# A change to a kernel

A Trainium2 kernel in raw Bass. Each change is traced through the code before it is run; then its result is given, and at the end why.

## The inputs

From the reference program:

~~~python
D_MODEL = 2048
BATCH = 1
SEQ = 256
DEPTH = 1
CTX_LEN = 256
GRID_W = 64
N_DIR = 2
D_MIX = D_MODEL
SSD_WIDTH = D_MIX // 2
GDN_WIDTH = D_MIX - SSD_WIDTH
SSD_HEAD_DIM = 64
SSD_HEADS = SSD_WIDTH // SSD_HEAD_DIM
SSD_GROUPS = 2
SSD_HEADS_PER_GROUP = SSD_HEADS // SSD_GROUPS
SSD_STATE = 128
SSD_CONV_DIM = SSD_WIDTH + 2 * SSD_GROUPS * SSD_STATE
GDN_HEAD_DIM = 128
GDN_HEADS = GDN_WIDTH // GDN_HEAD_DIM
GDN_CONV_DIM = 3 * GDN_WIDTH
CONV_K = 5
CHUNK = 128
EPS = 1e-6
OFF_XBC = D_MIX
OFF_DT = OFF_XBC + SSD_CONV_DIM
OFF_QKV = OFF_DT + N_DIR * SSD_HEADS
OFF_BETA = OFF_QKV + GDN_CONV_DIM
OFF_ALPHA = OFF_BETA + N_DIR * GDN_HEADS
IN_DIM = OFF_ALPHA + N_DIR * GDN_HEADS
DEPTH_2 = 2
ATTN_WIDTH = D_MODEL // 2
CONV_WIDTH = D_MODEL - ATTN_WIDTH
N_HEADS = 8
HEAD_DV = ATTN_WIDTH // N_HEADS
HEAD_DK = HEAD_DV // 2
N_CONV_GROUPS = 8
CONV_K_2 = 3
D_FF = 4 * D_MODEL
NUM_BUCKETS = 32
MAX_DISTANCE = 128
MAX_EXACT = NUM_BUCKETS // 2
Q_BLOCK = 128
NEG = -1e30
def setup_inputs(seed=0):
    out = dict(first_inputs(seed))
    for name, value in second_inputs(seed + 1).items():
        if name != "x":
            out[name + "_2"] = value
    return out
def setup_inputs(seed=0):
    import zlib
    import numpy as np
    out = dict(_drawn_inputs(seed))
    spreads = {}
    factors = {'conv_ssd_b': 4.064,
     'ssd_d': 2.739,
     'gdn_norm_w': 3.864,
     'q_norm_g_2': 7.083,
     'k_norm_g_2': 5.802,
     'lambda_q1_2': 2.673,
     'subln_g_2': 4.763}
    for name, (base, spread) in spreads.items():
        noise = np.random.default_rng([zlib.crc32(name.encode()), seed]).standard_normal(out[name].shape)
        drawn = base * np.exp(spread * noise) if base else spread * noise
        out[name] = jnp.asarray(drawn.astype(out[name].dtype))
    for name, factor in factors.items():
        out[name] = (out[name] * factor).astype(out[name].dtype)
    return out
~~~

## The kernel

This version passes the check below. Parts that the changes do not touch are left out, as marked.

~~~python
import math
import numpy as np
import concourse.bass as bass
from concourse import mybir
from contextlib import ExitStack
F32 = mybir.dt.float32
F32R = mybir.dt.float32r
ACT = mybir.ActivationFunctionType
ALU = mybir.AluOpType
AX = mybir.AxisListType
ds = bass.ds
P = 128
D = 2048
KT = D // P
L = 256
T = 512
C = T // P
ROW = 64
HG = 8
# ... lines 20 to 23 left out
BIG = 1e30
LEVELS = 7
PACKED = 5
B32 = 32
HEADS = 8
DK = 64
BUCKETS = 32
LAYERS = 2
LOG_EXP = "natural_log_exp_and_others"
FQ = 4
N_GATE = 16
U_ADA = 0
U_SMALL = 48 - N_GATE
U_GDN = U_SMALL + 1
U_BC = U_GDN + 4 * HG
U_SSD = U_BC + 4
U_WOUT = U_SSD + 2 * TS
U_LAYER = U_WOUT + KT
N_IN2 = 6 * HEADS
N_LAYER = N_IN2 + KT + 2 * FQ * KT
N_SEQ = U_LAYER + LAYERS * N_LAYER
N_UNITS = N_SEQ + N_GATE
RAW = 4
SUMS_AT = 10
SKEW = 48
SPL = 2
# ... lines 50 to 57 stand in the diff
CONST.update({"tri": KEEP, "pos": KEEP + 2 * P, "neg": KEEP + 4 * P, "level": LEVEL, "blk32": LEVEL + 2 * PACKED * 32,
              "minus": LEVEL + 2 * PACKED * 32 + P})
N_CONST = LEVEL + 2 * PACKED * 32 + 3 * P
# ... lines 61 to 72 left out
FILL_X = (None, (1, 9, 11), (1, 13, 15), (2, 1, 3), (2, 5, 7), (2, 10, 12), (3, 0, 2))
FILL_U = (None, ((1, 11, 13),), ((1, 15, KT), (2, 0, 1)), ((2, 3, 5),), ((2, 7, 10),), ((2, 12, KT),), ((3, 2, 3),))
# ... lines 75 to 85 left out
def constants():
    i, j = np.arange(P)[:, None], np.arange(P)[None, :]
    out = np.zeros((P, N_CONST), np.float32)
    def put(name, k, a):
        at = CONST[name] + k * P
        out[:, at:at + P] = a
    put("ident", 0, i == j)
    put("ones", 0, 1.0)
# ... lines 94 to 100 stand in the diff
        put("tri", d, le)
        put("pos", d, np.where(lt, 0.0, BIG))
        put("neg", d, np.where(le, 0.0, -BIG))
        for level in range(LEVELS):
# ... lines 105 to 107 left out
            if level < PACKED:
                at = CONST["level"] + d * PACKED * B32 + level * B32
                out[:, at:at + B32] = np.tile(((i == j) - 1.0 * off)[0:B32, 0:B32], (P // B32, 1))
# ... lines 111 to 126 left out
def stream_row(n):
    if not isinstance(n, int):
        return n + N_GATE
    if U_BC <= n < U_SSD:
        return U_BC + BC_ORDER[n - U_BC] + N_GATE
    if U_SSD < n < U_WOUT - 1:
        return n + (1 if (n - U_SSD) % 2 else -1) + N_GATE
    return ada_group(n // 4) * 4 + n % 4 if n < U_SMALL else n + N_GATE
class Unit:
    def __init__(self, c, i=0, groups=1):
        self.c, self.i, self.groups = c, i, groups
# ... lines 138 to 152 stand in the diff
    def __init__(self, eng, sem):
        self.eng, self.sem, self.base, self.n = eng, sem, 0, 0
    def begin(self, i, per, start=0):
        self.before, self.per = self.base + self.n, per
        self.base, self.n = i * per + (self.before - start * per), 0
    def end(self, turns):
# ... lines 159 to 164 left out
    def wait(self, at=None):
        self.eng.wait_ge(self.sem, self.base + self.n if at is None else at)
    def link(self, instruction):
        self.add(instruction)
        self.wait()
def build(nc, stream, x_dram, const_dram, bucket_dram, par_dram, rel_dram, out_dram, scratch):
    ctx = ExitStack()
    with ctx:
# ... lines 173 to 176 left out
        def put(name, cols, dt=F32, at=None):
            if at is None:
                at = top["at"]
                top["at"] = at + 4 * cols
            assert at + 4 * cols <= 4 * 53200, (name, at + 4 * cols - 4 * 53200)
            assert at % 32 == 0, (name, at)
            return nc.alloc_sbuf_tensor_at(name, [P, cols], dt, offset=ARENA0 + at)
        ARENA0 = nc.sbuf_base - 4 * 53200
        raw = [put(f"raw{r}", D) for r in range(RAW)]
        w_hi = [put(f"w_hi{s}", D, F32R) for s in range(SPL)]
        w_lo = [put(f"w_lo{s}", D, F32R) for s in range(SPL)]
# ... lines 188 to 190 left out
        cs = put("cs", 2 * KT)
        top["at"] += 4 * (P - SKEW - 2 * KT)
        X_RES = top["at"]
        x_res = put("x_res", KT * L)
        relb = put("relb", 16, at=4 * (RAW * D + 2 * SPL * D + P + 2 * KT * T))
# ... lines 196 to 208 left out
        scans = top["at"]
        xr = put("xr", KT * T)
        xsq = put("xsq", 2 * T)
# ... lines 212 to 219 stand in the diff
        tm = put("tm", C * P)
        gcum, gtot, gend, gexp, gdec = (put(n, C * 48) for n in ("gcum", "gtot", "gend", "gexp", "gdec"))
        gmul = put("gmul", 8)
        top["at"] = scans
        g_pad = [put(f"g_pad{j}", w) for j, w in enumerate((272, 528, 528))]
        g_acc = [put(f"g_acc{j}", w, at=X_RES + 4 * a) for j, (w, a) in enumerate(((264, 0), (520, 264), (520, 784), (264, 1304)))]
# ... lines 226 to 288 left out
        psum = [ctx.enter_context(nc.psum_tensor(f"bank{k}", [P, 512], F32)) for k in range(8)]
        def K(name, k=0, w=P):
            at = CONST[name] + k * P
            return keep[:, at:at + w] if at < KEEP else masks[:, at - KEEP:at - KEEP + w]
        def par(name, k=0, w=1):
            at = PAR[name][0]
            return pars[:, ds(at + k, w)] if not isinstance(k, int) else pars[:, at + k:at + k + w]
        IDENT, ONES = K("ident"), K("ones")
        EPS_C, QS_C, ONE_C, ZERO_C = (cols[:, k:k + 1] for k in range(4))
        raw_ready = [sem(f"raw_ready{r}") for r in range(RAW)]
# ... lines 299 to 305 stand in the diff
            dpre dexp tok_used aq_ready u32_set x32_mm x32_ready full_u uu_mm ut_ready nw_mm
            vn_mm vn_ready s_mm s_ready o_mm osq_ready oss o_rs head_done bc_ready b_turned
            bc_tok sx_pad sx_conv sx_ready sw_ready s_rows s_tok s_pre s_exp s_de_ready s_mc_ready st_mm h_ready
            y_mm z_ready scaled tile_done grp_sq grp_ss grp_rs y_hi y_ready gw_late acc_ready turned_ready flip_mm flip_read
# ... lines 310 to 320 stand in the diff
            dve.wait_ge(hi_ready, u.split)
            dve.tensor_tensor(w_lo[u.slot][:], raw[u.raw][:], w_hi[u.slot][:], ALU.subtract).then_inc(lo_ready, 1)
        def unit_mm(pe, u, hi, lo, n, comes=None, order=None, part=(0, KT)):
            if part[0] == 0:
                pe.wait_ge(lo_ready, u.split)
            acc = psum[u.bank][:, 0:n]
            first, final = (order[0], order[-1]) if order else (0, KT - 1)
            for k in (order or range(KT))[part[0]:part[1]]:
                if comes and k in comes[1]:
                    pe.wait_ge(comes[0], comes[1][k])
                wh, wl = (w[u.slot][:, k * P:(k + 1) * P] for w in (w_hi, w_lo))
                pe.matmul(acc, wh, lo[:, k, 0:n], start=(k == first), stop=False)
                pe.matmul(acc, wl, hi[:, k, 0:n], start=False, stop=False)
                last = pe.matmul(acc, wh, hi[:, k, 0:n], start=False, stop=(k == final))
            if part[1] == KT:
                last.then_inc(unit_done, 1)
        u_hi3, u_lo3 = (a[:].rearrange("p (k t) -> p k t", t=T) for a in (a_hi, a_lo))
# ... lines 338 to 344 left out
        def d3(ap, n):
            return ap.rearrange("p (a b) -> p a b", b=n)
# ... lines 347 to 357 left out
        def tiles(eng, g, per, body, own=None):
# ... lines 359 to 369 left out
        def pairs(eng, head, per=0, own=None):
# ... lines 371 to 377 left out
            if own:
                own.end(HEADS // 2 - 1)
        @block.sync
        def _(sp):
            def load(n, r):
# ... lines 383 to 411 stand in the diff
                            sp.dma_start(d3(x_res[:], L), x_dram[:, 0:L].rearrange("(k p) t -> p k t", p=P)).then_inc(S["x_loaded"], 16)
                        if n == U_LAYER + 7:
# ... lines 414 to 420 stand in the diff
                sp.dma_start(out_dram[q * 512:(q + 1) * 512, :].rearrange("(k p) t -> p k t", p=P),
                             d3(x_res[:, q * 4 * L:(q + 1) * 4 * L], L)).then_inc(S["out_done"], 16)
            sp.wait_ge(S["out_done"], 64)
            sp.wait_ge(S["rel_out"], 32)
        @block.gpsimd
        def _(pool):
# ... lines 427 to 439 stand in the diff
                last = pool.memset(g_pad[j][:], 0.0)
            last.then_inc(S["pads_set"], 1)
# ... lines 442 to 466 left out
            for e in range(2, 1 + 2 * LAYERS):
                pool.wait_ge(S["ss_mm"], e)
                own.add(pool.memset(n_acc[:], 0.0))
                ready, at = S["sx_upd"], (e - 1) * KT
                def squared(i):
                    pool.wait_ge(ready, i + (at + 1))
# ... lines 473 to 480 left out
                if e % 2 == 0:
                    l = e // 2 - 1
                    for q in range(FQ):
                        with pool.Fori(0, KT // 4) as i:
                            for j in range(4):
                                at = l * FQ * KT + q * KT + j + 1
                                pool.wait_ge(S["relu_ready"], i * 4 + at)
                                pool.wait_ge(S["mlp_ready"], i * 4 + at)
# ... lines 489 to 492 left out
        def _(pe):
            mm = pe.matmul
# ... lines 495 to 498 left out
            def turn(bank, tiles, at=0):
                for n, t in enumerate(tiles):
                    last = pe.transpose(psum[bank][:, at + n * P:at + (n + 1) * P], t, IDENT)
                return last
            def blocks(buf, d, n=4):
# ... lines 504 to 567 stand in the diff
            def head(i):
                def ahead(j, k0, k1):
                    unit_mm(pe, Unit(U_GDN + 4 + j, i), u_hi3, u_lo3, T if j in (1, 2) else L, part=(k0, k1))
                for d in range(2):
                    m = mm(psum[6 + d][:], row_of(32 + d * HG + i), rows[d][:], start=True, stop=True)
# ... lines 573 to 575 left out
                mm(psum[3][:, 0:L], ONES, g_X[:, T:T + L], start=True, stop=True).then_inc(S["g_ss"], 1)
# ... lines 577 to 628 left out
                for level in range(1, LEVELS):
                    m = within32(level) if level < PACKED else quarters32() if level == PACKED else halves64()
                    m.then_inc(S["x32_mm"], 1)
                    j, k0, k1 = FILL_X[level]
                    ahead(j, k0, k1 - 1)
                    if level == 2:
                        pe.wait_ge(S["aq_ready"], i + 1)
                        turn(2, kn).then_inc(S["nw_mm"], 1)
                        turn(3, [g_v[:, c * P:(c + 1) * P] for c in range(C)]).then_inc(S["nw_mm"], 1)
# ... lines 638 to 645 left out
                    j, k0, k1 = FILL_U[level][-1]
# ... lines 647 to 711 left out
            for t in range(TS):
# ... lines 713 to 737 left out
                for c in range(2):
                    o = [psum[7][e * 64:e * 64 + 64, c * P:(c + 1) * P] for e in range(2)]
                    for d in range(2):
                        b = (d * 2 + c) * 2
                        for e in range(2):
                            x = s_dt[:, (d * 2 + c) * P + e * 64:(d * 2 + c) * P + e * 64 + 64]
                            mm(o[e], x, s_M[:, (b + e) * P:(b + e + 1) * P], start=(c == 0 and d == 0), stop=False,
                               skip_group_check=True)
                        for e in range(2):
                            at = (d * 3 + ORDER[d].index(c) - 1) * P + e * 64
                            m = mm(o[e], s_H[:, at:at + 64], s_C[:, (b + e) * P:(b + e + 1) * P], start=False, stop=(d == 1),
                                   skip_group_check=True)
# ... lines 750 to 788 left out
            def first_normed(u, e):
                ready = (S["h_ready2"], {k: (e - 1) * KT + k + 1 for k in range(KT)})
# ... lines 791 to 795 left out
                for k in range(KT):
                    pe.wait_ge(S["x_sq"], k + 1)
                    mm(psum[2][:, 0:L], ONES, (n_sq, n_acc)[k % 2][:], start=(k == 0), stop=(k == KT - 1)
                       ).then_inc(S["x_sq_used" if k < KT - 1 else "ss_mm"], 1)
# ... lines 800 to 802 left out
            for l in range(LAYERS):
# ... lines 804 to 806 left out
                def turn_p(i, j):
                    pe.wait_ge(S["p_ready"], at(i, j))
                    turn(6, [b_s[:, L:L + P], b_s[:, 0:P], b_s[:, P:L]]).then_inc(S["pt_mm"], 1)
                def p_times_v(i, j):
# ... lines 811 to 813 left out
                    mm(psum[7][:, P:L], b_vt[:, P:L], b_pt[:, L:L + P], start=False, stop=True,
                       skip_group_check=True).then_inc(S["av_mm"], 1)
                def squares_sum(i, j):
                    pe.wait_ge(S["av_sq"], at(i, j))
                    mm(psum[7][:, L:2 * L], ONES, b_os[:], start=True, stop=True).then_inc(S["av_ss"], 1)
                def head(i, j):
# ... lines 820 to 832 left out
                    mm(psum[2][:], K("blk"), b_qs[:], start=True, stop=True).then_inc(S["qk_ss"], 1)
# ... lines 834 to 843 left out
                    turn(5, [b_v[:, 0:P], b_v[:, P:L]]).then_inc(S["vt_mm"], 1)
# ... lines 845 to 849 left out
                order = [k for k in range(KT - 1) if k != HEADS - 1] + [KT - 1, HEADS - 1]
# ... lines 851 to 856 left out
                for kind, q in MLP_ORDER:
                    if kind == "up":
                        hi, lo = h_hi3, h_lo3
                    else:
                        pe.wait_ge(S["mlp_ready"], (l * FQ + q + 1) * KT + 2)
# ... lines 862 to 873 left out
        def _(act):
            own = Chain(act, S["act_own"])
            f = act.activation
            def root(out, in_, tmp, scale, last, bias=None):
                own.link(f(tmp, in_, ACT.Ln, bias=EPS_C, scale=scale))
                f(out, tmp, ACT.Exp, bias=ZERO_C if bias is None else bias, scale=-0.5).then_inc(S[last], 1)
            act.dma_start(keep[:], const_dram[:, 0:KEEP]).then_inc(S["ld_par"], 16)
# ... lines 881 to 887 stand in the diff
                m = act.copy(rows4(g_pad[j][:, 2:PADW]), d3(bank[:, 0:L], ROW))
                if j:
# ... lines 890 to 896 stand in the diff
                m = f(d3(out[:, 0:L], ROW), rows4(g_acc[j][:, 0:264]), ACT.Silu)
                if j:
# ... lines 899 to 903 left out
            def head(i, more):
# ... lines 905 to 907 left out
                act.wait_ge(unit_done, z.n + 1)
# ... lines 909 to 922 left out
                for level in range(1, LEVELS):
# ... lines 924 to 929 left out
                    elif level == PACKED:
                        act.wait_ge(S["full_u"], i * 2 + 1)
                        for g in (2, 1, 0, 3):
                            m = act.copy(quarter(g_U, g, g % 2), d3(psum[6][g * B32:(g + 1) * B32, 0:P], B32))
                        m.then_inc(S["ut_ready"], 1)
                        act.wait_ge(S["full_u"], i * 2 + 2)
# ... lines 936 to 942 stand in the diff
                            half = d3(g_U[r, d * 512:d * 512 + 512], P)[:, :, 64 - d * 64:P - d * 64]
                            act.copy(half, d3(psum[6 + d][r, L:2 * L], 64)).then_inc(S["ut_ready"], 1)
                    if level == 2:
                        padded(u.ahead(4), 1)
                    if level in (3, 4):
                        out, kind, bank = ((g_ke, 2, 2), (g_vb, 1, 3))[level - 3]
# ... lines 949 to 955 left out
                for step in range(4):
                    for d in range(2):
                        act.wait_ge(S["vn_mm"], i * 8 + (2 * step + d + 1))
                        act.copy(g_vn[:, d * P:(d + 1) * P], psum[6 + d][:, 0:P]).then_inc(S["vn_ready"], 1)
# ... lines 960 to 966 left out
                if more:
                    own.link(silu(i, 1, 1))
# ... lines 969 to 971 left out
                act.preload_act_table_set(LOG_EXP)
                root(g_M[0][:, L:2 * L], psum[5][:, 0:L], g_M[0][:, 0:L], 1.0 / P, "o_rs")
# ... lines 974 to 986 stand in the diff
                    act.wait_ge(ld_x[k // 4], 16)
                if k >= 2:
                    act.wait_ge(S["sq0_used"], k - 1)
                f(xsq[:, (k % 2) * T:(k % 2 + 1) * T], xr[:, k * T:(k + 1) * T], ACT.Square).then_inc(S["sq0"], 1)
            act.wait_ge(S["rel_copy"], 1)
# ... lines 992 to 998 stand in the diff
                for v in range(2):
# ... lines 1000 to 1020 stand in the diff
            f(sm_e[:], sm_e[:], ACT.Ln, bias=ONE_C).then_inc(S["sm_soft"], 1)
            act.wait_ge(S["sm_mul"], 1)
# ... lines 1023 to 1032 stand in the diff
            f(gend[:], gend[:], ACT.Exp).then_inc(S["sm_exp"], 1)
# ... lines 1034 to 1040 stand in the diff
            squared()
            silu(0, 0, 2)
            act.preload_act_table_set(LOG_EXP)
# ... lines 1044 to 1047 left out
            def x_padded(u):
                act.wait_ge(unit_done, u.n + 1)
                bank = psum[u.bank]
                act.copy(rows4(s_pad[:, 2:PADW]), d3(bank[:, 0:L], ROW))
                act.copy(s_pad[:, PADW:PADW + L], bank[:, L:T]).then_inc(S["sx_pad"], 1)
# ... lines 1053 to 1059 left out
            def z_silu(i, t, u):
                act.wait_ge(unit_done, u.n + 1)
                f(x_res[:, ds(i * (2 * L) + t * L, L)], psum[u.bank][:, 0:L], ACT.Silu).then_inc(S["z_ready"], 1)
# ... lines 1063 to 1077 left out
            act.copy(s_cb[:], psum[4][:]).then_inc(S["bc_tok"], 1)
# ... lines 1079 to 1085 left out
            def y_high(q):
                act.copy(a_hi[:, q * 1024:(q + 1) * 1024], x_res[:, q * 1024:(q + 1) * 1024]).then_inc(S["y_hi"], 1)
# ... lines 1088 to 1108 left out
            def gate_load(i, j):
                row = i * 4 + (GATE_ROW + j)
# ... lines 1111 to 1114 left out
            act.wait_ge(S["scaled"], 1)
# ... lines 1116 to 1118 left out
            act.wait_ge(S["scaled"], 2)
# ... lines 1120 to 1153 left out
            for l in range(LAYERS):
# ... lines 1155 to 1168 left out
                def pt_copy(i, j):
                    act.wait_ge(S["pt_mm"], at(i, j))
                    act.copy(b_pt[:], psum[6][:, 0:3 * P]).then_inc(S["pt_ready"], 1)
                def conv_high(i, j):
                    act.wait_ge(S["conv_f32"], at(i, j))
                    act.copy(a_hi[:, ds(i * (2 * L) + (HEADS + j) * L, L)], b_co[:]).then_inc(S["conv_hi"], 1)
# ... lines 1175 to 1180 left out
                def av_hi(i, j):
                    act.wait_ge(S["attn_f32"], at(i, j))
                    act.copy(a_hi[:, ds(i * (2 * L) + j * L, L)], b_o[:]).then_inc(S["attn_hi"], 1)
                def head(i, j):
# ... lines 1185 to 1203 left out
                    act.copy(b_vt[:], psum[5][:, 0:L]).then_inc(S["vt_ready"], 1)
# ... lines 1205 to 1220 left out
                for kind, q in MLP_ORDER:
                    def turn_(i, j):
                        u = Unit(c + j, i)
                        if kind == "up":
# ... lines 1225 to 1228 left out
                            act.copy(a_hi[:, ds(tile, L)], hbuf[:, (2 + j % 2) * L:(3 + j % 2) * L]).then_inc(S["hi_relu"], 1)
# ... lines 1230 to 1236 left out
        def _(dve):
            own = Chain(dve, S["dve_own"])
            tt, ts, stt = dve.tensor_tensor, dve.tensor_scalar, dve.scalar_tensor_tensor
# ... lines 1240 to 1248 left out
                conv(g_pad[j], g_acc[j], 520 if j else 262,
                     lambda k: par("conv_gdn", i * TAPS + ((j * HG + h) * TAPS + k))).then_inc(S["conv_done"], 1)
            def conv_bc(i, h, j):
# ... lines 1252 to 1259 stand in the diff
                for k in range(KT):
                    dve.wait_ge(S["sq0"], k + 1)
                    sq = xsq[:, (k % 2) * T:(k % 2 + 1) * T]
                    if k:
                        dve.wait_ge(S["sq0_used"], k)
                        tt(rs1[:], rs1[:], sq, ALU.add).then_inc(S["sq0_used"], 1)
                    else:
                        dve.tensor_copy(rs1[:], sq).then_inc(S["sq0_used"], 1)
            def coefs(p):
                dve.wait_ge(S["ada_cols"], 2 * p + 1)
                x = slice(32 + 8 * p, 40 + 8 * p)
                tt(d3(mods[:, x], 2), d3(psum[3][:, x], 2), bc(par("b_ada", 16 + 4 * p, 4), 2), ALU.add).then_inc(S["coef_set"], 1)
                dve.wait_ge(S["coef_set"], p + 1)
                own.link(stt(d3(coef[:, 8 * p:8 * p + 8], 2), d3(mods[:, x], 2), 1.0, bc(par("pre", 4 * p, 4), 2),
                             ALU.add, ALU.mult))
            def shifts(p):
                dve.wait_ge(S["ada_cols"], 2 * p + 2)
                x = slice(8 * p, 8 * p + 8)
                tt(d3(mods[:, x], 2), d3(psum[5][:, x], 2), bc(par("b_ada", 4 * p, 4), 2), ALU.add).then_inc(S["shift_set"], 1)
                dve.wait_ge(S["shift_set"], p + 1)
            def scaled(k):
                for v in range(2):
                    x = xr[:, k * T + v * L:k * T + (v + 1) * L]
                    m = stt(x, x, coef[:, 2 * k + v:2 * k + v + 1], rs1[:, v * L:(v + 1) * L], ALU.mult, ALU.mult)
                m.then_inc(S["u_f32"], 1)
            def low(k):
                dve.wait_ge(S["u_hi"], k + 1)
                for v in range(2):
# ... lines 1288 to 1322 stand in the diff
            for d in range(2):
# ... lines 1324 to 1332 stand in the diff
            def head_cols(kind, k=0):
                return wk_g[:].rearrange("p (h k d c) -> p h k d c", k=len(KINDS_G), d=2, c=C)[:, :, kind]
            def by_head(a):
                return a.rearrange("p c (d h) -> p h d c", d=2)
            def tile_cols(kind, d):
                return wk_s[:].rearrange("p (t k d c a) -> p t k d c a", k=len(KINDS_S), d=2, c=C, a=2)[:, :, kind, d]
# ... lines 1339 to 1354 left out
            tt(sel2[:], IDENT[:, 0:HALF], IDENT[:, HALF:P], ALU.add).then_inc(S["row_ready"], 1)
            dve.wait_ge(S["row_hi"], 2)
            for d in range(2):
                tt(rows[d][HALF:P, :], psum[6 + d][HALF:P, :], rows[d][HALF:P, :], ALU.subtract).then_inc(S["row_ready"], 1)
# ... lines 1359 to 1361 left out
            def head(i, more):
# ... lines 1363 to 1376 left out
                tt(g_k[:], g_k[:], g_M[0][:, 0:T], ALU.mult).then_inc(S["kn_ready"], 1)
# ... lines 1378 to 1414 left out
                for level in range(1, LEVELS):
                    dve.wait_ge(S["x32_mm"], i * 6 + level)
                    if level < PACKED:
                        tt(packed(g_X32), packed(psum[4][:, 0:8 * B32]), packed_mask(level), ALU.mult).then_inc(S["x32_ready"], 1)
                    else:
                        k, w = ((0, P), (L, L))[level - PACKED]
                        tt(g_X32[:, 0:w], psum[4][:, k:k + w], K("minus", 0, w), ALU.mult).then_inc(S["x32_ready"], 1)
# ... lines 1422 to 1462 left out
                split_dve(dve, u.ahead(8))
                dve.wait_ge(S["o_rs"], i + 1)
                own.link(stt(g_vn[:], psum[4][:, 0:L], par("gdn_norm"), g_M[0][:, L:2 * L], ALU.mult, ALU.mult))
                z = x_res[:, ds(i * L + HG * L, L)]
                tt(z, z, g_vn[:], ALU.mult).then_inc(S["head_done"], 1)
# ... lines 1468 to 1473 stand in the diff
                head(i, i < HG - 1)
            leave(dve, 1)
# ... lines 1476 to 1478 left out
            def group_scaled(g):
# ... lines 1480 to 1483 left out
                m.then_inc(S["scaled"], 1)
            def y_low(q, n):
                dve.wait_ge(S["y_hi"], n)
                x = slice(q * 1024, (q + 1) * 1024)
                tt(a_lo[:, x], x_res[:, x], a_hi[:, x], ALU.subtract).then_inc(S["y_ready"], 1)
            conv_tile(0, 0)
            dve.wait_ge(S["bc_tok"], 1)
            for g in range(2):
                def tile(i, t, more):
# ... lines 1493 to 1544 left out
                    tt(z, z, s_y[:], ALU.mult).then_inc(S["tile_done"], 1)
# ... lines 1546 to 1555 left out
            dve.tensor_reduce(small[:, 16:20], d3(b_s[:, 0:4 * DK], DK), AX.X, ALU.add).then_inc(S["lam_d"], 1)
# ... lines 1557 to 1560 left out
            with dve.Fori(0, KT // 4) as i:
                own.begin(i, 12)
                for j in range(4):
                    dve.wait_ge(gate_in[j % 2], i * 32 + 16 * (j // 2 + 1))
                    acc = gate_acc[:, ds(i * 512, 512)]
# ... lines 1566 to 1726 left out
def kernel(**inputs):
# ... lines 1728 to 1749 left out
        for kind, q in MLP_ORDER:
# ... lines 1751 to 1754 left out
    stream = np.concatenate(parts)
# ... lines 1756 to 1760 left out
        at, w = PAR[name]
# ... lines 1762 to 1802 left out
~~~

## The check

Each version is built for the chip and then run in the instruction-level simulator with its race detector on. The run must end, and the outputs must be finite and agree with the reference within bounds. A version can fail by a data race, a semaphore race, a deadlock, NaN or inf, wrong values, a read of memory that it has not written, or a refusal by the build. The simulator fills memory that was never written with NaN and refuses most reads of bytes that still belong to an earlier tile.

## Change 1, to the kernel above

~~~diff
--- before.py
+++ after.py
@@ -50,8 +50,16 @@
 BC_ORDER = (2, 0, 1, 3)
 PAIRS = 4
 GATE_ROW = 32
-NATIVE = tuple(n for n in range(U_SMALL) if n % 4 == 2)
-SPLIT = [n for n in range(U_SMALL + SPL) if n not in NATIVE]
+QUARTERS = 4
+FIRST = U_SMALL + QUARTERS
+QUARTER_AT = (12, 21, 30, FIRST - 1)
+FRONT, _next = [], 0
+for _p in range(FIRST):
+    if _p in QUARTER_AT:
+        FRONT.append(("quarter", QUARTER_AT.index(_p)))
+    else:
+        FRONT.append(("ada", _next))
+        _next += 1
 CONST = {"ident": 0, "ones": P, "flip": 2 * P, "blk": 3 * P, "sel": 4 * P}
 KEEP = 4 * P + 8
 LEVEL = KEEP + 6 * P
@@ -94,7 +102,8 @@
     put("flip", 0, i + j == P - 1)
     put("blk", 0, i // DK == j // DK)
     for r in range(4):
-        out[r, CONST["sel"] + r % 2] = 1.0
+        for v in range(2):
+            out[r * B32 + v, CONST["sel"] + v] = 1.0
     for d in range(2):
         le = i <= j if d == 0 else i >= j
         lt = j < i if d == 0 else j > i
@@ -138,15 +147,10 @@
         self.n = c + i * (4 * groups)
         self.raw = c % RAW
         self.turn = c // RAW + i * groups
-        self.bank = c % 2
-        early = c < U_SMALL + SPL and c in SPLIT
-        order = SPLIT.index(c) if early else c - len(NATIVE)
-        self.slot = order % SPL
-        self.split = self.n - (c - order) + 1
-        if early:
-            self.frees = SPLIT[order - SPL] + 1 if order >= SPL else None
-        else:
-            self.frees = self.n - SPL + 1
+        self.bank = {U_GDN + 1: 2, U_GDN + 2: 4}.get(self.n, c % 2) if isinstance(self.n, int) else c % 2
+        self.slot = (c - U_SMALL) % SPL
+        self.split = self.n - FIRST + 1
+        self.frees = self.n - SPL + 1
     def ahead(self, k):
         return Unit(self.c + k, self.i, self.groups)
 class Chain:
@@ -212,8 +216,8 @@
         rs1 = put("rs1", T)
         ln1 = put("ln1", T)
         mrow = [put(f"mrow{k}", 512, at=X_RES + 4 * (1536 + 512 * k)) for k in range(2)]
-        c4 = put("c4", 4 * KT, F32R)
         coef = put("coef", 2 * KT)
+        c32 = put("c32", KT * B32, at=X_RES + 4 * 1024)
         sm = put("sm", T, at=X_RES + 4 * 3072)
         sm_e = put("sm_e", T, at=X_RES + 4 * 3584)
         top["at"] = scans + 4 * SMALL_AT
@@ -299,7 +303,7 @@
         ld_x = [sem(f"ld_x{r}") for r in range(4)]
         gate_in = [sem(f"gate_in{r}") for r in range(2)]
         hi_ready, lo_ready, unit_done = sem("hi_ready"), sem("lo_ready"), sem("unit_done")
-        names = """ld_par ld_masks ld_rel cols_set c_silu c_ready sq0 sq0_used x_sq x_sq_used ss1 rs1_ready coef_set shift_set
+        names = """q_hi q_lo q_done ld_par ld_masks ld_rel cols_set sq0 sq0_used x_sq x_sq_used ss1 rs1_ready coef_set shift_set
             gate_used gate_mm mo_sq mo_sq_used
             mrow_ready ada_cols u_f32 u_hi u_ready sm_lin sm_soft sm_mul sm_beta sm_turned tm_ready sm_sums
             row_mm row_hi row_ready sm_cum sm_exp left pads_set pad_ready conv_done gw_ready g_rows g_ss sq_ready gr_ready kn_ready gram ks_mm r_ready
@@ -310,11 +314,11 @@
             rel_mm rel_copy rel_out x_loaded ss_mm rs_ready h_hi_ready h_ready2 lam_e lam_d qk_f32 qk_sq rs_qk
             qk_ready qk_ss score_mm v_ready vt_mm vt_ready sc_ready p_exp p_ready pt_mm pt_ready
             av_mm av_sq av_ss av_rs attn_f32 attn_hi conv_f32 conv_hi yt_ready sx_upd relu_ready sq_relu hi_relu
-            mlp_ready x_final out_done rel_set bias_ready dve_own act_own pool_own""".split()
+            mlp_ready x_final out_done bias_ready dve_own act_own pool_own""".split()
         S = {n: sem(n) for n in names}
-        def split_act(act, u):
+        def split_act(act, u, freed=False):
             act.wait_ge(raw_ready[u.raw], (u.turn + 1) * 16)
-            if u.frees is not None:
+            if not freed:
                 act.wait_ge(unit_done, u.frees)
             act.copy(w_hi[u.slot][:], raw[u.raw][:]).then_inc(hi_ready, 1)
         def split_dve(dve, u):
@@ -383,29 +387,35 @@
                 at = stream_row(n)
                 sp.dma_start(raw[r][:], stream[ds(at, 1) if not isinstance(at, int) else slice(at, at + 1)]
                              .rearrange("a p m -> p (a m)")).then_inc(raw_ready[r], 16)
-            def free(n):
-                if n in NATIVE:
-                    sp.wait_ge(unit_done, n + 1)
+            def free(p):
+                kind, m = FRONT[p]
+                if kind == "ada":
+                    sp.wait_ge(unit_done, m + 1)
                 else:
-                    sp.wait_ge(lo_ready, Unit(n).split)
+                    sp.wait_ge(S["q_lo"], 2 * m + 2)
+            def quarter(m, r):
+                row = stream_row(U_SMALL)
+                sp.dma_start(d3(raw[r][:], D // QUARTERS), stream[row:row + 4, :, m * D // QUARTERS:(m + 1) * D // QUARTERS]
+                             .rearrange("a p m -> p a m")).then_inc(raw_ready[r], 16)
             for n in range(RAW):
                 load(n, n)
             for r in range(4):
                 sp.dma_start(d3(xr[:, r * 4 * T:(r + 1) * 4 * T], T),
                              x_dram[r * 512:(r + 1) * 512, :].rearrange("(k p) t -> p k t", p=P)).then_inc(ld_x[r], 16)
-            for n in range(RAW, U_SMALL + RAW):
-                free(n - RAW)
-                load(n, n % RAW)
-            for begin, end in ((U_SMALL // RAW + 1, U_BC // RAW), ((U_LAYER + 12) // RAW, N_SEQ // RAW)):
+            for p in range(RAW, FIRST + RAW):
+                free(p - RAW)
+                kind, n = FRONT[p] if p < FIRST else ("unit", p)
+                (quarter if kind == "quarter" else load)(n, p % RAW)
+            for begin, end in ((FIRST // RAW + 1, U_BC // RAW), ((U_LAYER + 12) // RAW, N_SEQ // RAW)):
                 with sp.Fori(begin, end) as i:
                     for r in range(RAW):
                         late = int(end == U_BC // RAW and r == U_GDN % RAW)
-                        sp.wait_ge(lo_ready, i * RAW + (r + late - RAW + 1 - len(NATIVE)))
+                        sp.wait_ge(lo_ready, i * RAW + (r + late - RAW + 1 - FIRST))
                         load(i * RAW + r, r)
                 if end == U_BC // RAW:
                     for n in range(end * RAW, (U_LAYER + 12) // RAW * RAW):
                         late = int(n in (U_BC, U_BC + RAW))
-                        sp.wait_ge(lo_ready, n + late - RAW + 1 - len(NATIVE))
+                        sp.wait_ge(lo_ready, n + late - RAW + 1 - FIRST)
                         load(n, n % RAW)
                         if n == U_WOUT + 9:
                             sp.wait_ge(S["y_ready"], 4)
@@ -414,7 +424,7 @@
                             sp.wait_ge(S["flip_read"], 8)
                             sp.dma_start(scratch[1], bias[:]).then_inc(S["rel_out"], 16)
             for n in range(N_SEQ // RAW * RAW, N_SEQ):
-                sp.wait_ge(lo_ready, n - RAW + 1 - len(NATIVE))
+                sp.wait_ge(lo_ready, n - RAW + 1 - FIRST)
                 load(n, n % RAW)
             for q in range(4):
                 sp.wait_ge(S["x_final"], 4 * (q + 1))
@@ -427,13 +437,14 @@
             own = Chain(pool, S["pool_own"])
             pool.dma_start(relb[0:BUCKETS, :], rel_dram).then_inc(S["ld_rel"], 16)
             pool.dma_start(onehot[0:BUCKETS + 1, :], bucket_dram).then_inc(S["ld_rel"], 16)
-            pool.memset(relb[BUCKETS:BUCKETS + 1, :], -BIG).then_inc(S["rel_set"], 1)
-            pool.wait_ge(S["rel_set"], 1)
+            pool.memset(relb[BUCKETS:BUCKETS + 1, :], -BIG).then_inc(S["cols_set"], 1)
+            pool.wait_ge(S["cols_set"], 1)
             pool.memset(EPS_C, EPS)
+            pool.memset(c32[:], 0.0)
             pool.memset(QS_C, -0.5 * math.log(HG * 16))
             pool.memset(ONE_C, 1.0)
             pool.memset(ZERO_C, 0.0).then_inc(S["cols_set"], 1)
-            pool.wait_ge(S["ss1"], 1)
+            pool.wait_ge(S["shift_set"], PAIRS)
             pool.dma_start(masks[:], const_dram[:, KEEP:N_CONST]).then_inc(S["ld_masks"], 16)
             pool.wait_ge(S["u_ready"], KT)
             for j in range(3):
@@ -504,64 +515,79 @@
                 return [buf[:, (d * n + c) * P:(d * n + c + 1) * P] for c in range(n)]
             pe.wait_ge(S["ld_par"], 32)
             pe.wait_ge(S["ld_rel"], 32)
-            pe.wait_ge(S["rel_set"], 1)
+            pe.wait_ge(S["cols_set"], 1)
             mm(psum[5][0:16, 0:DIST], relb[0:BUCKETS + 1, :], onehot[0:BUCKETS + 1, :], start=True, stop=True).then_inc(S["rel_mm"], 1)
             def squares():
                 pe.wait_ge(S["sq0_used"], KT)
                 mm(psum[4][:], ONES, rs1[:], start=True, stop=True).then_inc(S["ss1"], 1)
-            pe.wait_ge(S["c_ready"], 1)
+            pe.wait_ge(S["cols_set"], 3)
             def to_columns(g):
                 pe.wait_ge(S["mrow_ready"], g + 1)
                 if g >= 2:
                     pe.wait_ge(S["shift_set" if g % 2 else "coef_set"], g // 2)
                 for j in range(4):
                     at = ada_group(g) * 8 + j * 2
-                    m = mm(psum[3 + 2 * (g % 2)][:, at:at + 2], mrow[g % 2][0:4, j * P:(j + 1) * P], K("sel", 0, 2)[0:4, :],
+                    m = mm(psum[3 + 2 * (g % 2)][:, at:at + 2], mrow[g % 2][:, j * P:(j + 1) * P], K("sel", 0, 2),
                            start=True, stop=True)
                 m.then_inc(S["ada_cols"], 1)
-            def native(u, out, q):
-                pe.wait_ge(raw_ready[u.raw], (u.turn + 1) * 16)
-                for k in range(4):
-                    m = mm(out[0:2, :], cs[:, (q * 4 + k) * 2:(q * 4 + k) * 2 + 2], raw[u.raw][:, k * 512:(k + 1) * 512],
-                           start=False, stop=False)
+            def modulation(p, n):
+                g, q = n // 4, n % 4
+                pe.wait_ge(raw_ready[p % RAW], (p // RAW + 1) * 16)
+                for t in range(4):
+                    m = mm(psum[6 + g % 2][t * B32:(t + 1) * B32, :], c32[:, (q * 4 + t) * B32:(q * 4 + t + 1) * B32],
+                           raw[p % RAW][:, t * 512:(t + 1) * 512], start=(q == 0), stop=(q == 3), skip_group_check=True)
                 m.then_inc(unit_done, 1)
-            def halves(u, out, q):
-                for w, ready in ((w_hi, hi_ready), (w_lo, lo_ready)):
-                    pe.wait_ge(ready, u.split)
-                    for k in range(4):
-                        m = mm(out[0:4, :], c4[:, (q * 4 + k) * 4:(q * 4 + k) * 4 + 4], w[u.slot][:, k * 512:(k + 1) * 512],
-                               start=(q + k == 0 and w is w_hi), stop=(q * 4 + k == 15 and w is w_lo))
-                m.then_inc(unit_done, 1)
-            for g in range(2 * PAIRS):
-                for q in range(4):
-                    u = Unit(4 * g + q)
-                    (native if u.n in NATIVE else halves)(u, psum[6 + g % 2], q)
-                    if u.n == RAW + 1:
+            def quarter(m):
+                slot = m % SPL
+                for j in range(4):
+                    if j % 2 == 0:
+                        pe.wait_ge(S["q_lo"], 2 * m + j // 2 + 1)
+                    u = Unit(U_SMALL + j)
+                    n = L if j == 1 else T
+                    acc = psum[u.bank][:, 0:n]
+                    for i in range(4):
+                        k = 4 * m + i
+                        if j == 0:
+                            pe.wait_ge(S["u_ready"], k + 1)
+                        wh, wl = (w[slot][:, (j * 4 + i) * P:(j * 4 + i + 1) * P] for w in (w_hi, w_lo))
+                        pe.matmul(acc, wh, u_lo3[:, k, 0:n], start=(k == 0), stop=False)
+                        pe.matmul(acc, wl, u_hi3[:, k, 0:n], start=False, stop=False)
+                        last = pe.matmul(acc, wh, u_hi3[:, k, 0:n], start=False, stop=(k == KT - 1))
+                    if m == QUARTERS - 1:
+                        last.then_inc(unit_done, 1)
+                if m < QUARTERS - 1:
+                    last.then_inc(S["q_done"], 1)
+            done = 0
+            for p, (kind, n) in enumerate(FRONT):
+                if kind == "quarter":
+                    to_columns(done)
+                    done += 1
+                    quarter(n)
+                else:
+                    modulation(p, n)
+                    if n == RAW + 1:
                         squares()
-                    if q == 2 and g:
-                        to_columns(g - 1)
-            to_columns(2 * PAIRS - 1)
-            def first_unit(j, k0=0, k1=KT):
-                unit_mm(pe, Unit(U_GDN + j), u_hi3, u_lo3, T if j in (1, 2) else L, part=(k0, k1))
-            unit_mm(pe, Unit(U_SMALL), u_hi3, u_lo3, T, comes=(S["u_ready"], {k: k + 1 for k in range(KT)}))
-            first_unit(0)
-            first_unit(1, 0, 4)
+                    if n // 4 > done:
+                        to_columns(done)
+                        done += 1
+            def first_gate(k0, k1):
+                unit_mm(pe, Unit(U_GDN + 3), u_hi3, u_lo3, L, part=(k0, k1))
+            first_gate(0, 2)
             pe.wait_ge(S["sm_beta"], 1)
-            turn(2, [sm_e[:, c * P:(c + 1) * P] for c in range(C)]).then_inc(S["sm_turned"], 1)
-            first_unit(1, 4, KT)
+            turn(5, [sm_e[:, c * P:(c + 1) * P] for c in range(C)]).then_inc(S["sm_turned"], 1)
+            first_gate(2, 6)
             pe.wait_ge(S["tm_ready"], 1)
             pe.wait_ge(S["ld_masks"], 16)
             log = d3(tm[:], P)[:, :, 0:48]
             for d in range(2):
                 mm(d3(psum[3][:, d * 192:d * 192 + 192], 48), K("tri", d), log, start=True, stop=True)
-            mm(d3(psum[4][:, 0:192], 48), ONES, log, start=True, stop=True).then_inc(S["sm_sums"], 1)
+            mm(d3(psum[5][:, 0:192], 48), ONES, log, start=True, stop=True).then_inc(S["sm_sums"], 1)
             for d in range(2):
                 for c in range(C):
                     for g in (slice(0, HALF), slice(HALF, P)):
                         m = mm(psum[6 + d][g, c * P:(c + 1) * P], tm[:, c * P:c * P + HALF], K("tri", d), start=True, stop=True)
             m.then_inc(S["row_mm"], 1)
-            first_unit(2)
-            first_unit(3)
+            first_gate(6, KT)
             def row_of(r):
                 return sel2[:, r:r + 1].broadcast_to([P, P])
             pe.wait_ge(S["row_ready"], 3)
@@ -881,7 +907,7 @@
             act.dma_start(pars[:, 0:N_PAR], par_dram).then_inc(S["ld_par"], 16)
             def quarter(a, g, d):
                 return d3(a[g * B32:(g + 1) * B32, d * 512:d * 512 + 512], P)[:, :, (g ^ 1) * B32:(g ^ 1) * B32 + B32]
-            def padded(u, j, split=True):
+            def padded(u, j, split=2):
                 v = u.ahead(j)
                 act.wait_ge(unit_done, v.n + 1)
                 bank = psum[v.bank]
@@ -890,7 +916,7 @@
                     m = act.copy(g_pad[j][:, PADW:PADW + L], bank[:, L:T])
                 m.then_inc(S["pad_ready"], 1)
                 if split:
-                    split_act(act, v.ahead(2))
+                    split_act(act, v.ahead(split))
             def silu(i, k, j):
                 out = (g_q, g_k, g_v)[j]
                 act.wait_ge(S["conv_done"], i * 3 + (k * 3 + j + 1))
@@ -936,7 +962,7 @@
                         for g in (1, 2):
                             m = act.copy(quarter(g_T, g, 1 - g % 2), d3(psum[5][g * B32:(g + 1) * B32, 0:P], B32))
                         m.then_inc(S["ut_ready"], 1)
-                        padded(u.ahead(4), 2, False)
+                        padded(u.ahead(4), 2, 0)
                     else:
                         for d in range(2):
                             r = slice(d * 64, d * 64 + 64)
@@ -974,13 +1000,10 @@
                 if not more:
                     act.wait_ge(S["conv_done"], i * 3 + 4)
                     padded(Unit(U_BC + 3), 0)
-            act.wait_ge(S["cols_set"], 1)
+            act.wait_ge(S["cols_set"], 2)
             act.wait_ge(S["ld_par"], 32)
             own.link(f(cs[:], par("c", 0, 2 * KT), ACT.Silu))
-            act.copy(d3(c4[:], 4)[:, :, 0:2], d3(cs[:], 2)).then_inc(S["c_silu"], 1)
-            for n in range(RAW):
-                if n not in NATIVE:
-                    split_act(act, Unit(n))
+            act.copy(d3(c32[:], B32)[:, :, 0:2], d3(cs[:], 2)).then_inc(S["cols_set"], 1)
             act.preload_act_table_set(LOG_EXP)
             for k in range(KT):
                 if k % 4 == 0:
@@ -992,7 +1015,7 @@
             act.dma_start(scratch[0], by_dist[0:16, :]).then_inc(S["rel_out"], 16)
             def modulation_row(g):
                 act.wait_ge(unit_done, 4 * g + 4)
-                act.copy(mrow[g % 2][0:4, :], psum[6 + g % 2][0:4, :]).then_inc(S["mrow_ready"], 1)
+                act.copy(mrow[g % 2][:], psum[6 + g % 2][:]).then_inc(S["mrow_ready"], 1)
             def high(k):
                 act.wait_ge(S["u_f32"], k + 1)
                 act.wait_ge(S["shift_set"], k // 4 + 1)
@@ -1000,21 +1023,31 @@
                     x = slice(k * T + v * L, k * T + (v + 1) * L)
                     m = f(a_hi[:, x], xr[:, x], ACT.Identity, bias=mods[:, 2 * k + v:2 * k + v + 1])
                 m.then_inc(S["u_hi"], 1)
-            for n in range(RAW, U_SMALL + 2):
-                if n not in NATIVE:
-                    split_act(act, Unit(n))
-                if n == RAW + 2:
-                    act.wait_ge(S["ss1"], 1)
-                    root(rs1[:], psum[4][:], ln1[:], 1.0 / D, "rs1_ready")
-                if n % 4 == 1 and n > 4:
-                    modulation_row(n // 4 - 1)
-                k = (n - 12) // 8 * 4 + n % 4
-                if n >= 12 and n % 8 >= 4:
-                    high(k)
-            for k in range(KT - 4, KT):
+            def quarter_high(m):
+                p = QUARTER_AT[m]
+                act.wait_ge(raw_ready[p % RAW], (p // RAW + 1) * 16)
+                if m >= SPL:
+                    act.wait_ge(S["q_done"], m - SPL + 1)
+                for h in range(2):
+                    x = slice(h * D // 2, (h + 1) * D // 2)
+                    act.copy(w_hi[m % SPL][:, x], raw[p % RAW][:, x]).then_inc(S["q_hi"], 1)
+            modulation_row(0)
+            act.wait_ge(S["ss1"], 1)
+            root(rs1[:], psum[4][:], ln1[:], 1.0 / D, "rs1_ready")
+            for m in range(QUARTERS):
+                modulation_row(2 * m + 1)
+                if m < QUARTERS - 1:
+                    for k in range(4 * m, 4 * m + 4):
+                        high(k)
+                    modulation_row(2 * m + 2)
+                    quarter_high(m)
+            high(KT - 4)
+            quarter_high(QUARTERS - 1)
+            for k in range(KT - 3, KT):
                 high(k)
+            act.wait_ge(S["q_done"], QUARTERS - 1)
+            split_act(act, Unit(U_GDN + 3), True)
             act.wait_ge(S["sm_lin"], 1)
-            split_act(act, Unit(U_SMALL + 2))
             own.link(f(sm_e[:], sm[:], ACT.Abs))
             own.link(f(sm_e[:], sm_e[:], ACT.Exp, scale=-1.0))
             f(gmul[:, 0:1], par("a_log"), ACT.Exp)
@@ -1023,10 +1056,11 @@
             f(sm_e[64:96, :], sm[64:96, :], ACT.Exp, scale=-1.0).then_inc(S["sm_beta"], 1)
             act.wait_ge(S["pads_set"], 1)
             act.wait_ge(S["rel_out"], 16)
-            padded(Unit(U_GDN), 0)
+            padded(Unit(U_GDN), 0, 0)
             act.wait_ge(S["sm_turned"], 1)
-            act.copy(tm[:], psum[2][:]).then_inc(S["tm_ready"], 1)
-            padded(Unit(U_GDN), 1)
+            act.copy(tm[:], psum[5][:]).then_inc(S["tm_ready"], 1)
+            padded(Unit(U_GDN), 1, 0)
+            split_act(act, Unit(U_GDN + 4))
             act.wait_ge(S["sm_cum"], 1)
             f(gexp[:], gcum[:], ACT.Exp)
             f(gdec[:], gtot[:], ACT.Exp)
@@ -1034,7 +1068,7 @@
             act.wait_ge(S["row_mm"], 1)
             for d in range(2):
                 act.copy(rows[d][:], psum[6 + d][:]).then_inc(S["row_hi"], 1)
-            padded(Unit(U_GDN), 2)
+            padded(Unit(U_GDN), 2, 0)
             silu(0, 0, 0)
             own.link(silu(0, 0, 1))
             act.wait_ge(S["r_ready"], 1)
@@ -1252,8 +1286,6 @@
                 dve.wait_ge(S["pad_ready"], i * 3 + (h * 3 + j + 1))
                 conv(g_pad[j % 3], g_acc[j], 520 if j in (1, 2) else 262,
                      lambda k: par("conv_ssd", (8 + BC_ORDER[j]) * TAPS + k)).then_inc(S["conv_done"], 1)
-            dve.wait_ge(S["c_silu"], 1)
-            tt(d3(c4[:], 4)[:, :, 2:4], d3(cs[:], 2), d3(c4[:], 4)[:, :, 0:2], ALU.subtract).then_inc(S["c_ready"], 1)
             dve.wait_ge(S["rel_mm"], 1)
             dve.tensor_copy(by_dist[0:16, :], psum[5][0:16, 0:DIST]).then_inc(S["rel_copy"], 1)
             def square_sum():
@@ -1288,35 +1320,31 @@
                     x = slice(k * T + v * L, k * T + (v + 1) * L)
                     m = stt(a_lo[:, x], xr[:, x], mods[:, 2 * k + v:2 * k + v + 1], a_hi[:, x], ALU.add, ALU.subtract)
                 m.then_inc(S["u_ready"], 1)
-            for n in range(U_SMALL + 2):
-                if n not in NATIVE:
-                    split_dve(dve, Unit(n))
-                if n == RAW - 1:
-                    square_sum()
-                if n == 7:
-                    dve.wait_ge(S["rs1_ready"], 1)
-                if n % 8 == 7:
-                    coefs(n // 8)
-                if n % 8 == 3 and n > 8:
-                    shifts(n // 8 - 1)
-                if n >= 8 and n % 8 < 4 and n < U_SMALL:
-                    scaled((n // 8 - 1) * 4 + n % 8)
-                if n >= 13 and (n - 13) % 8 < 4:
-                    low((n - 13) // 8 * 4 + (n - 13) % 8)
-            for k in range(KT - 4, KT):
-                scaled(k)
-            shifts(PAIRS - 1)
-            for k in range(KT - 4, KT):
-                low(k)
+            def quarter_low(m, h):
+                dve.wait_ge(S["q_hi"], 2 * m + h + 1)
+                x = slice(h * D // 2, (h + 1) * D // 2)
+                tt(w_lo[m % SPL][:, x], raw[QUARTER_AT[m] % RAW][:, x], w_hi[m % SPL][:, x], ALU.subtract).then_inc(S["q_lo"], 1)
+            square_sum()
+            dve.wait_ge(S["rs1_ready"], 1)
+            for m in range(QUARTERS):
+                coefs(m)
+                for k in range(4 * m, 4 * m + 4):
+                    scaled(k)
+                if m:
+                    quarter_low(m - 1, 0)
+                    quarter_low(m - 1, 1)
+                shifts(m)
+                for k in range(4 * m, 4 * m + 4):
+                    low(k)
+                    if m == QUARTERS - 1 and k % 4 < 2:
+                        quarter_low(m, k % 4)
             dve.wait_ge(unit_done, U_SMALL + 1)
             ts(sm[:], psum[0][:], par("sign"), par("dt_bias"), ALU.mult, ALU.add).then_inc(S["sm_lin"], 1)
-            split_dve(dve, Unit(U_SMALL + 2))
+            split_dve(dve, Unit(U_GDN + 3))
             dve.wait_ge(S["sm_soft"], 1)
             own.add(stt(sm[:], sm[:], 0.0, sm_e[:], ALU.max, ALU.add))
             own.link(tt(gmul[:, 1:2], gmul[:, 0:1], par("mul"), ALU.mult))
             ts(sm_e[:], sm[:], gmul[:, 1:2], None, ALU.mult).then_inc(S["sm_mul"], 1)
-            dve.wait_ge(S["ld_masks"], 16)
-            split_dve(dve, Unit(U_GDN + 2))
             conv_head(0, 0, 0)
             dve.wait_ge(S["sm_sums"], 1)
             cum3, tot3, end3, exp3, dec3 = (d3(a[:], 48) for a in (gcum, gtot, gend, gexp, gdec))
@@ -1324,9 +1352,8 @@
                 b = d3(psum[3][:, d * 192:d * 192 + 192], 48)
                 dve.tensor_copy(cum3[:, :, d * 16:d * 16 + 16], b[:, :, d * 16:d * 16 + 16])
                 own.add(dve.tensor_copy(cum3[:, :, 32 + d * 8:40 + d * 8], b[:, :, 32 + d * 8:40 + d * 8]))
-            own.link(dve.tensor_copy(gtot[:], psum[4][:, 0:192]))
+            own.link(dve.tensor_copy(gtot[:], psum[5][:, 0:192]))
             tt(gend[:], gtot[:], gcum[:], ALU.subtract).then_inc(S["sm_cum"], 1)
-            split_dve(dve, Unit(U_GDN + 3))
             conv_head(0, 0, 1)
             dve.wait_ge(S["sm_exp"], 1)
             tm3 = d3(tm[:], P)
@@ -1468,6 +1495,7 @@
                 if not more:
                     conv_bc(i, 1, 3)
                     split_dve(dve, Unit(U_SSD + 1))
+            dve.wait_ge(S["ld_masks"], 16)
             split_dve(dve, Unit(U_GDN + 4))
             conv_head(0, 0, 2)
             for i in range(HG):
~~~

### Trace

1. Hunks in order.
 - Constants: NATIVE/SPLIT give way to QUARTERS, FIRST, QUARTER_AT and FRONT.
 - `sel` gets ones at rows 32r+v.
 - Unit: new banks, slot, split, frees.
 - SBUF: c4 goes; `c32` sits at X_RES+4*1024, 512 columns.
 - Semaphores: q_hi, q_lo, q_done come; c_silu, c_ready, rel_set go; cols_set now counts 1, 2, 3.
 - SP: ring by front position, quarter loads, lo_ready offset by FIRST.
 - Pool: c32 memset; mask DMA waits on shift_set.
 - PE: column-tiled modulation in banks 6/7, quarter matmuls in banks 0, 1, 2, 4, sm transposes and sums moved to bank 5.
 - ACT and DVE: front loops rewritten, padded's split argument is now a distance, ld_masks wait moved.

2. Constants. U_SMALL = 32, U_GDN = 33, FIRST = 36, QUARTER_AT = (12, 21, 30, 35). FRONT gives ada 0-11 at p0-11, quarter 0 at 12, ada 12-19 at 13-20, quarter 1 at 21, ada 20-27 at 22-29, quarter 2 at 30, ada 28-31 at 31-34, quarter 3 at 35. That is 32 ada and 4 quarters. Quarters replace units 32-35, so position 36 is unit 36 = U_GDN+3, and `c % RAW`, `c // RAW` still match: raw 0, count 160.

3. Quarter data. Rows 48..51 hold units 32..35, and `"a p m -> p a m"` puts unit j, k-tile i at column j*512+i*128. PE reads `(j * 4 + i) * P`, the same place. Half h covers j = 2h, 2h+1; PE waits `2 * m + j // 2 + 1` at j = 0 and 2. The widths T, L, T, T fit units 32, 33, 34, 35. The DMA walks partitions in dim 0 only.

4. Modulation arithmetic. c32 columns 32k and 32k+1 hold cs, the rest zero. Quadrant t accumulates q = 0..3 of k = 4q+t, started at q = 0, stopped at q = 3. Each start clears only its own 32-partition quadrant, as the Trainium skill's PSUM page gives the zero region, so four groups in one bank do not undo each other. mrow is the full 128x512; contraction with `sel` adds rows 32t+v over t into column v. All 128 PSUM rows are written, so the full copy reads nothing stale. The column tiles start at 0/32/64/96, which are legal.

5. c32 writers. Pool counts cols_set 1 (relb), then memsets EPS_C, c32, ..., and ZERO_C gives 2. ACT waits 2, writes c32 and gives 3; PE waits 3. Can 2 arrive with c32 unfinished? Each Q7 core is FIFO and completion needs all eight cores, so the last memset's completion covers the earlier ones. The increments are ordered 1, 2, 3 by waits, so no foreign increment can meet a wait. Whether onehot or by_dist share columns 1024-1536 is in left-out lines. Among printed tiles, relb is elsewhere by its size of 16; mrow starts at 1536, sm at 3072. g_acc[2] and [3] overlap it, but DVE reaches conv only after `unit_done, U_SMALL + 1`, past the last modulation.

6. PE's to_columns walk. g=0 follows ada 4, g=1 ada 8, g=2 at p12, g=3 after ada 16, g=4 at p21, g=5 after ada 24, g=6 at p30, g=7 at p35. Is a bank restarted before its copy? ada 8 restarts bank 6 after to_columns(0) saw mrow_ready 1; ada 12 restarts bank 7 after to_columns(1); ada 16 after g=2; ada 28 (bank 7) after g=5. All ordered. mrow reuse: modulation_row(2) needs unit_done 12, issued behind to_columns(0); row 7 needs 32, behind to_columns(5), and matmuls complete in order.

7. Deadlock walk, start. ACT does modulation_row(0) (unit_done 4) before waiting for ss1; PE's to_columns(0) after ada 4 needs only that row, then ada 5 and `squares()` give ss1. DVE has summed squares by then. Row 1 needs unit_done 8; to_columns(1) gives ada_cols 2, so shifts(0) and high(0..3) run. Row 2 at unit_done 12, then quarter_high(0) on raw 0 at 64. PE p12: to_columns(2) wants coef_set 1, held. DVE coefs(1) gets ada_cols 3 before the quarter, then quarter_low(0).

8. Middle and last trips. m=2: row 5 at 24, highs 8-11, row 6 at 28, quarter_high(2) wants q_done 1, given at p12. SP's load of p34 waits q_lo 6; DVE needs ada_cols 7, issued by PE at p30 before quarter 2, so ada 31 at p34 does get its data. m=3: row 7 at 32, to_columns(7), shifts(3), high(12), quarter_high(3) with q_done 2; DVE alternates low(12), quarter_low(3,0), low(13), quarter_low(3,1), needing u_hi 13, q_hi 7, u_hi 14, q_hi 8. ACT's order is high 12, both halves, high 13: no cycle.

9. Slots. Quarters use m%2. Unit 36 slot 0: q_done 3 frees quarter 2's slot. Unit 37 slot 1: frees = 36, and unit_done is 32+4 after quarter 3. splits are 1 and 2; the SP loop's first wait at n=40 is 1, and n=41 with late is 3, unit 38, already loaded. ACT splits 36 before waiting sm_lin, and DVE splits 36 before sm_soft, so first_gate's lo_ready 1 arrives ahead of sm_beta.

10. Banks. Bank 4 held ss1, read by root before rs1_ready and thus before quarter 0. Bank 0 is reused by unit 36 behind lo_ready 1, which DVE gives after reading psum[0] into sm. Bank 5: shifts(3) is read before sm_lin, then the transposes, ACT's tm copy and tm_ready, then sums, read by DVE before row_ready. Banks 2 and 4 are read by padded 1 and 2, ahead of silu in ACT's FIFO; the head's first writes to them fall partly in left-out lines, but the printed `turn(2, kn)` waits aq_ready. Register-indexed units keep c%2, so only n = 34 and 35 move, and padded's int Units agree.

11. Masks. PE waits ld_masks before `tri`; DVE reaches sm_sums behind that, so moving its wait later exposes nothing. The pool's shift_set 4 precedes u_ready 16. Other padded callers printed use the default 2 or a zero.

12. Weighing. Every count, slot and bank that can be formed agrees. The riskiest new access is c32 in the X_RES area, initialised by Pool and then overwritten by ACT; `act.wait_ge(S["cols_set"], 2)` and PE's wait for 3 close its ordering, while its neighbours in left-out lines stay unproven. Forecast: the version should pass.

Verdict before the run: it passes the check (chance of passing: 82 in 100).

### Result

The version passed the check. It also gave the right result on a Trainium2 chip.

## Why change 1 passed

A near version failed with a data race:

~~~text
RaceCondition: Single-core race (core 0)
WRITE(c32_79) without proper synchronization with prior op WRITE(relb_61) that updates ld_rel to 16, but this WRITE only waited on ld_rel >= 0. The prior op is SDMA packets on SWDGE queue 0 (qPoolDynamic) engines 0,1,2,3,4,5,6,7,8,9,10,11,12,13,14,15 (#0 on engine 0).
Prior Instruction I-451 :  PL DMACopy out=[dt.float32@relb_61_set:[[16, 32], [1, 16]]] in=[dt.float32@rel_set:[[16, 32], [1, 16]]] queue=qPoolDynamic mode=Copy oob_is_err=True cce_op=AluOpType.bypass single_packet=False ant_dge_precooked=False  update:S[ld_rel]+=16
Current Instruction I-456 :  PL Memset out=[dt.float32@c32_79_set:[[512, 128], [1, 512]]] mode=Const constant=0 
~~~

From that version to this one:

~~~diff
--- before.py
+++ after.py
@@ -218,5 +218,5 @@
         mrow = [put(f"mrow{k}", 512, at=X_RES + 4 * (1536 + 512 * k)) for k in range(2)]
         coef = put("coef", 2 * KT)
-        c32 = put("c32", KT * B32, at=X_RES)
+        c32 = put("c32", KT * B32, at=X_RES + 4 * 1024)
         sm = put("sm", T, at=X_RES + 4 * 3072)
         sm_e = put("sm_e", T, at=X_RES + 4 * 3584)
~~~

The easiest break was the home of `c32`, a new 512-column tile cleared by Pool right after Pool starts two DMAs. `relb` is placed by `at=4 * (RAW * D + 2 * SPL * D + P + 2 * KT * T)`, column 32896. `X_RES` comes out at the same column if the left-out lines before `cs` hold 16384 + 48 columns.

Pool issues `pool.dma_start(relb[0:BUCKETS, :], rel_dram)` and reaches `pool.memset(c32[:], 0.0)` with only `pool.wait_ge(S["cols_set"], 1)` between, which follows the memset of row 32, not the DMA. With `c32` at `X_RES`, the tile covered `relb`. The message names that pair: the memset I-456 "only waited on ld_rel >= 0" against the DMA I-451.

Here `X_RES + 4 * 1024` gives `c32` columns 1024 to 1535 of the area. `relb` keeps 0 to 15 and `mrow` starts at 1536, so the unordered pair shares no byte. No wait was added; the addresses alone protect it.

The rule is the Trainium skill's DMA page: a DMA's data has landed only at its full completion count. The message applies it to the write after it. The chip result given is right.

The trace in hindsight. The forecast was right. Step 5 decided it, but one of its reasons is false: "relb is elsewhere by its size of 16". Size places nothing; the printed offset is column 32896, and the near version shows `relb` under a `c32` put at `X_RES`. The true closing fact is columns 0 to 15 against 1024 to 1535. Its ordering of `cols_set` 1, 2, 3 is right but does not cover the DMA into `relb`. Steps 2 to 4 and 6 to 9 recount correctly. Step 5 left `onehot` and `by_dist` to left-out lines, and step 10 left the head's first writes to banks 2 and 4; the pass shows no clash there.

To carry over. When a tile is given a hand-set address in a shared area, compute the column ranges of every printed neighbour from its offset. For each overlap with a DMA, look for a wait on the DMA's own completion semaphore rather than on the semaphore of a memset on the same engine, as `cols_set` is here.
